# A change to a kernel

A Trainium2 kernel in raw Bass. Each change is traced through the code before it is run; then its result is given, and at the end why.

## The inputs

From the reference program:

~~~python
D_MODEL = 1024
BATCH = 1
SEQ = 128
DEPTH = 2
DEC_BATCH = 1
DEC_SEQ = 512
PAST_LEN = 128
GRID_W = 64
EPS = 1e-6
MIX_WIDTH = D_MODEL
POOL_WIDTH = D_MODEL // 4
POOL_GROUPS = 4
POOL_GROUP_DIM = POOL_WIDTH // POOL_GROUPS
POOL_WINDOWS = (2, 4, 8, 16)
GLA_HEADS = 4
GLA_DV = 64
GLA_DK = 32
GLA_WIDTH = GLA_HEADS * GLA_DV
GLA_GATE_RANK = 16
GLA_GATE_TAU = 16.0
GLA_CHUNK = 64
ATTN_HEADS = 8
ATTN_KV_HEADS = 2
ATTN_GROUP = ATTN_HEADS // ATTN_KV_HEADS
HEAD_DIM = 64
ATTN_WIDTH = ATTN_HEADS * HEAD_DIM
WINDOW = 128
ATTN_BLOCK = 128
ROPE_THETA = 10000.0
NEG_INF = -1e30
PEER_HEADS = 8
PEER_N_KEYS = 128
PEER_N_EXPERTS = PEER_N_KEYS * PEER_N_KEYS
PEER_QUERY_DIM = 128
PEER_TOPK = 16
PEER_TOKEN_BLOCK = 128
IN_SIZES = (POOL_WIDTH, GLA_HEADS * GLA_DK, GLA_HEADS * GLA_DK, GLA_WIDTH, GLA_WIDTH, GLA_GATE_RANK, GLA_GATE_RANK, ATTN_HEADS * HEAD_DIM, ATTN_KV_HEADS * HEAD_DIM, ATTN_KV_HEADS * HEAD_DIM)
IN_WIDTH = 1824
~~~

The reference program's inputs, by name, type and shape:

~~~text
x_prompt: float32 [1, 128, 1024]
x_sample: float32 [1, 512, 1024]
cache_k: float32 [1, 2, 128, 2, 64]
cache_v: float32 [1, 2, 128, 2, 64]
state_fwd: float32 [1, 2, 4, 32, 64]
state_bwd: float32 [1, 2, 4, 32, 64]
c: float32 [1, 1024]
c_ctx: float32 [1024]
w_ada: float32 [2, 1024, 6144]
b_ada: float32 [2, 6144]
norm1_g: float32 [2, 1024]
norm2_g: float32 [2, 1024]
w_in: float32 [2, 1024, 1824]
pool_w: float32 [2, 4, 64, 64]
pool_scale: float32 [2, 256]
gla_gate_w_f: float32 [2, 16, 128]
gla_gate_b_f: float32 [2, 128]
gla_gate_w_b: float32 [2, 16, 128]
gla_gate_b_b: float32 [2, 128]
gla_norm_g: float32 [2, 256]
attn_sink: float32 [2, 8]
w_out: float32 [2, 1024, 1024]
peer_wq: float32 [2, 1024, 1024]
peer_subkeys: float32 [2, 8, 2, 128, 64]
peer_u: float32 [2, 16384, 1024]
peer_v: float32 [2, 16384, 1024]
final_norm_g: float32 [1024]
~~~

## The kernel

This version passes the check below. Parts that the changes do not touch are left out, as marked.

~~~python
import numpy as np
import concourse.bass as bass
from concourse import mybir
F32 = mybir.dt.float32
BF16 = mybir.dt.bfloat16
U32 = mybir.dt.uint32
ALU = mybir.AluOpType
ACT = mybir.ActivationFunctionType
AX = mybir.AxisListType.X
P = 128
D = 1024
DEPTH = 2
KT = D // P
# ... lines 14 to 37 left out
NMOD = 6 * KT
# ... lines 39 to 48 left out
def build(nc, a, out, depth=DEPTH):
# ... lines 50 to 62 left out
    modT = sb("modT", DEPTH * 2 * NMOD)
    acols = sb("acols", DEPTH * (NMOD + 2 * KT))
# ... lines 65 to 81 left out
    modrow_d = nc.dram_tensor("modrow_d", (DEPTH, 2 * NMOD, P), F32, kind="Internal").ap()
# ... lines 83 to 96 left out
    mTs = [region(modT, q * 2 * NMOD, 2, 6, KT) for q in range(DEPTH)]
    b_cols = [region(acols, q * (NMOD + 2 * KT), 6, KT) for q in range(DEPTH)]
    n_cols = [region(acols, q * (NMOD + 2 * KT) + NMOD, 2, KT) for q in range(DEPTH)]
# ... lines 100 to 205 left out
    def ada_col(lay, v, n):
        return modT[:, (lay * 2 + v) * NMOD + n:(lay * 2 + v) * NMOD + n + 1]
# ... lines 208 to 307 left out
    for l in range(depth):
# ... lines 309 to 370 left out
        ADA_EARLY = NMOD - FIRST_MOD - sum(ADA_STEP)
# ... lines 372 to 388 left out
        with nc.Block() as block:
            @block.sync
            def _(sp):
# ... lines 392 to 424 left out
                if l == 0:
                    for i in range(2, sum(ADA_STEP)):
                        load_ada2(i)
                    sp.wait_ge(ada_used, NMOD - FIRST_MOD)
# ... lines 429 to 437 left out
                sp.dma_start(modrow_d[l], modt[0:2 * NMOD]).then_inc(stored, 16)
# ... lines 439 to 490 left out
            def _(pe):
# ... lines 492 to 538 left out
                def turn_mod():
                    free("mod")
                    pe.wait_ge(mod_ready, 1)
                    pe.transpose(ps[0:2 * NMOD, 6, 0:P], modT[:, l * 2 * NMOD:(l + 1) * 2 * NMOD], ident[:, :]).then_inc(u_mm, 1)
# ... lines 543 to 844 left out
            def _(dve):
# ... lines 846 to 852 left out
                def step_ada(s):
# ... lines 854 to 859 left out
                    if s == len(ADA_STEP) - 1:
                        if l == 0:
                            dve.wait_ge(ada_used, NMOD - FIRST_MOD)
# ... lines 863 to 865 left out
                def evac(n):
# ... lines 867 to 891 left out
                    elif n == "mod":
                        dve.tensor_copy(modt[0:2 * NMOD], ps[0:2 * NMOD, 6, 0:P]).then_inc(u_dve, 1)
# ... lines 894 to 1026 left out
                    normed_rows(dve, c)
                    for k in range(KT):
                        turned_prompt(dve, mT, k)
                dve.wait_ge(pads_ready, 5)
                for u, n in enumerate(UNITS[:EARLY_UNITS]):
                    evac(n)
                    early_ada(u)
                if l == 0:
                    dve.wait_ge(ada_used, ADA_EARLY)
                    c.wait()
                c.link(dve.tensor_scalar(nsink, nsink, -1.0, None, ALU.mult))
                for s in range(PSTEPS):
                    evac(SLOT2.get(s - 1))
                    if s == KT0_STEP + 1:
                        state_out(0)
                    if s == KT0_STEP + 2:
                        keys_out(1)
                        state_out(2)
                    if SC0_STEP <= s - 1 < SC0_STEP + NB:
                        chunk_copy(s - 1 - SC0_STEP)
                    if 1 <= s <= NPAIR:
                        denominators(s - 1)
                    if s < NPAIR:
                        head_max(s)
                    evac(SLOT1.get(s))
                    if s == KT0_STEP:
                        keys_out(0)
                    if KT0_STEP < s <= KT0_STEP + 2:
                        state_out(2 * (s - KT0_STEP) - 1)
                    if SC0_STEP <= s < SC0_STEP + NB:
                        chunk_probs(s - SC0_STEP)
                    gla_part(s)
                    if 1 <= s <= NPAIR:
                        copy_probs(s - 1)
                    step_ada(s)
        barrier()
        R2 = 2 * PH
        WO = (2, 3, 4, 0, 1)
        QUNITS = [(b, 1, 4 * i, 4, 2 + i) for b in DB for i in range(2)] + [(0, 2, 2 * i, 2, 2 + i % 2) for i in range(4)]
        OP_BANKS = (6, 2, 0, 0, 0)
        TR_BANKS = (4, 2, 2, 2, 2)
        HT_COUNT = (KT, 2 * KT, 3 * KT, 3 * KT + 2, 3 * KT + 4)
        NQ = len(QUNITS)
        Y_BANKS = (2, 3, 4, 5, 6, 7)
        qTb = region(proj, 0, NB, PH, P)
        sc2 = region(proj, 5120, R2, NKEY)
        hot = region(proj, 5120, PH, TOPK, TOPK)
        cand2 = region(proj, 5120, PH, NCAND)
        cand = region(proj, 7168, PH, NCAND)
        rise = region(proj, 7680, PH, TOPK)
        back = region(proj, 7808, PH, TOPK)
        ijU = region(proj, 7168, 2, SLOTS).bitcast(U32)
        ijF = region(proj, 7424, 2, SLOTS)
        topv = region(proj, 7968, PH, TOPK)
        posF = region(proj, 8096, PH, TOPK)
        packed = region(proj, 8224, PH, TOPK)
        zs = region(proj, 8352, PH)
        rz = region(proj, 8360, PH)
        packU = region(proj, 8224, SLOTS).bitcast(U32)
        siF = region(proj, 8368, R2, TOPK)
        siU = region(proj, 8624, R2, TOPK).bitcast(U32)
        posU = region(proj, 8624, PH, TOPK).bitcast(U32)
        sv = region(proj, 8880, R2, TOPK)
        skT = region(proj, 9136, PH, NKEY)
        scH = (region(modbc, 3 * D, PH, NKEY), region(modbc, 7 * D, PH, NKEY))
        utab = region(arena, 0, UR, KT, P)
        hidden = region(arena, UR * D, AR, ND)
        gring = region(arena, UR * D + AR * ND, GR, ND)
        vtab = region(arena, 8192, VR, D)
        wT = region(arena, 8192 + VR * D, WR, ND)
        pairs_ring = [region(rows, 2 * D, 2 * D), region(proj, 0, 2 * D), region(proj, 2 * D, 2 * D),
                      region(modbc, D, 2 * D), region(modbc, 5 * D, 2 * D)]
        BASE = len(pairs_ring)
        pairs_ring += [region(arena, 8192 + q * 2 * D, 2 * D) for q in range(4)]
        RING = len(pairs_ring)
        dots = region(rows, 4 * D, len(GB), SLOTS)
        coef = region(rows, 4 * D + NG, len(GB), SLOTS)
        ysum = [hT[:, :, q * P:(q + 1) * P] for q in range(2)]
        late_junk = region(proj, 6 * D, D)
        late_ada = [region(proj, q * D, D) for q in (7, 8)]
# ... lines 1107 to 1120 stand in the diff
        before = [max([p for p in range(n) if slots[p] == slots[n]], default=None) for n in range(NPAIRS)]
        def landings(n):
            return 16 * (landed_before[slots[n]] + slots[:n].count(slots[n]) + 1)
        def pairs_upto(j):
            return min(NPAIRS, N_U + ((NPAIRS - N_U) * (j + 1) + 119) // 120)
        def u_bank(j):
            return j % 2 if j < 6 else j % 4 if j < 32 else j % 8
        def u_prior(j):
            return max([p for p in range(j) if u_bank(p) == u_bank(j)], default=None)
        def sc_row(r):
            return scH[r // PH][:, r % PH]
        SENT0 = l * 16 * len(DB) * SLOTS
        SENT_ALL = SENT0 + 16 * len(DB) * SLOTS
        with nc.Block() as block:
            @block.sync
            def _(sp):
                def load_u(j):
                    if j >= JBLK:
                        return
                    if j == 0:
                        sp.wait_ge(wo_mm, NB - 1)
                    if j >= UR:
                        sp.wait_ge(ut_mm, j - UR + 1)
                    sp.dma_start(utab[:, j % UR], a["peer_ut"][l, j]).then_inc(ut_landed[j % UR], 16)
                def keep_hidden(j):
                    sp.wait_ge(ut_gelu, j + 1)
                    sp.dma_start(act_d[j], hidden[:, j % AR]).then_inc(act_kept[j % AR], 16)
                def load_v(j):
                    if j >= JBLK:
                        return
                    if j >= VR:
                        sp.wait_ge(vt_mm, j - VR + 1)
                    sp.dma_start(vtab[:, j % VR], a["peer_uv"][(l * NKEY + j) * P:(l * NKEY + j + 1) * P, D:2 * D]).then_inc(
                        vt_landed[j % VR], 16)
                def load_hidden(j):
                    if j >= JBLK:
                        return
                    if j >= WR:
                        sp.wait_ge(vt_mm, j - WR + 1)
                    sp.wait_ge(act_kept[j % AR], 16 * (j // AR + 1))
                    sp.dma_start(wT[:, j % WR], act_d[j]).then_inc(act_back[j % WR], 16)
                def load_g(j):
                    if j >= JBLK:
                        return
                    if j == 0:
                        sp.wait_ge(g_sent, SENT_ALL)
                    if j >= GR:
                        sp.wait_ge(ut_gated, j - GR + 1)
                    sp.dma_start(gring[:, j % GR], gate_d[l][j]).then_inc(gm_landed[j % GR], 16)
                def mod_rows(dst_m, src_m, n):
                    src = bass.AP(tensor=modrow_d.tensor, offset=l * 12 * D + src_m * D, ap=[[0, P], [6 * D, 2], [1, n * D]])
                    dst = modbc[:, :].rearrange("p (v n) -> p v n", v=2)[:, :, dst_m * D:(dst_m + n) * D]
                    return sp.dma_start(dst, src)
                def gate_row(v):
                    src = bass.AP(tensor=modrow_d.tensor, offset=(l * 12 + v * 6 + 2) * D, ap=[[0, P], [1, D]])
                    return sp.dma_start(mb[:, v, G1], src)
                def load_ada(n):
                    if n >= 2:
                        sp.wait_ge(ada_used, n - 1)
                    sp.dma_start(late_ada[n % 2], a["w_adaT"][l + 1, n]).then_inc(w_landed[n % 2], 16)
                gate_row(1).then_inc(loaded, 16)
                sp.wait_ge(loaded, 16)
                sp.dma_start(w_q, a["w_q"][l].rearrange("(k p) n -> p k n", p=P)).then_inc(wq_landed, 16)
                gate_row(0).then_inc(rows_landed, 16)
                mod_rows(SH2, 3, 2).then_inc(rows_landed, 16)
                sp.dma_start(xb[:, 0:DB[0]], (a["x"] if l == 0 else xs_d)[0:DB[0]].rearrange("b p d -> p b d")).then_inc(x_landed, 16)
                sp.dma_start(skT, a["skT"][l]).then_inc(sk_landed, 16)
                for j in range(UR):
                    load_u(j)
                sp.wait_ge(x_ready, NB)
                mod_rows(G1, 5, 1).then_inc(g2_landed, 16)
                for j in range(JBLK):
                    keep_hidden(j)
                    load_u(UR + j)
                    if l + 1 < depth:
                        if j == ADA_J[0]:
                            sp.wait_ge(routed, 2)
                            for v in range(2):
                                src = bass.AP(tensor=silu_d.tensor, offset=v * D, ap=[[0, P], [1, D]])
                                sp.dma_start(late_silu[v], src).then_inc(silu_landed, 16)
                        for n in range(NMOD):
                            if ADA_J[n] == j:
                                load_ada(n)
                    if j == JBLK - 4:
                        sp.wait_ge(row_used, N_WIDE)
# ... lines 1206 to 1217 left out
            def _(pool):
# ... lines 1219 to 1243 left out
                for i in range(len(DB) * PH):
                    scatter(i // PH, i % PH)
                    if i >= HEADS_FIRST:
                        for _ in range(PAIRS_HEAD):
# ... lines 1248 to 1253 left out
            def _(dve):
# ... lines 1255 to 1455 left out
                for n in range(N_U):
# ... lines 1457 to 1459 left out
                    if l + 1 < depth:
                        for m in range(NMOD):
                            if ADA_PAIR[m] == n:
                                late_dots(m)
                if l + 1 < depth:
                    dve.wait_ge(ada_used, NMOD)
                    c.wait()
                    ada_finish(dve, c, l + 1, 0, 2)
                done = N_U
# ... lines 1469 to 1487 left out
            def _(act):
# ... lines 1489 to 1566 left out
                for j in range(JBLK):
# ... lines 1568 to 1577 left out
                    if PAIR_J <= j < PAIR_J + N_U:
                        if j == PAIR_J:
                            act.wait_ge(routed, 1)
                        weigh(j - PAIR_J)
                for n in range(N_U, NPAIRS):
# ... lines 1583 to 1752 left out
def layout(i):
# ... lines 1754 to 1765 left out
    d["w_adaT"] = f["w_ada"].transpose(0, 2, 1).reshape(L, NMOD, P, D)
    d["acols"] = np.concatenate([np.concatenate([f["b_ada"][q].reshape(NMOD, P).T, f["norm1_g"][q].reshape(KT, P).T,
# ... lines 1768 to 1813 left out
~~~

## The check

Each version is built for the chip and then run in the instruction-level simulator with its race detector on. The run must end, and the outputs must be finite and agree with the reference within bounds. A version can fail by a data race, a semaphore race, a deadlock, NaN or inf, wrong values, a read of memory that it has not written, or a refusal by the build. The simulator fills memory that was never written with NaN and refuses most reads of bytes that still belong to an earlier tile.

## Change 1, to the kernel above

~~~diff
--- before.py
+++ after.py
@@ -1107,14 +1107,14 @@
         late_silu = [modbc[:, q:q + D] for q in (3 * D, 7 * D)]
         NPAIRS = len(GB) * SLOTS
         LAG = 2
-        PAIR_J, N_U, N_WIDE = 42, 84, 76
+        PAIR_J, N_U, N_WIDE = 64, 62, 54
         STEPS = 10
         SC_PE = {7: 3, 13: 4}
         SC_OUT = {6: 2, 12: 3, 21: 4}
         EXP_AT = {11: 1, 19: 2, 29: 3, 40: 4}
-        HEADS_FIRST, PAIRS_HEAD = 9, 5
-        ADA_PAIR = [12 + 3 * n // 2 for n in range(NMOD)]
-        ADA_J = [max(PAIR_J + ADA_PAIR[n - 2] + 4, 50) if n >= 2 else 46 for n in range(NMOD)]
+        HEADS_FIRST, PAIRS_HEAD = 24, 0
+        ADA_PAIR = [4 + 9 * n // 8 for n in range(NMOD)]
+        ADA_J = [max(PAIR_J + ADA_PAIR[n - 2] + 4, PAIR_J + 8) if n >= 2 else PAIR_J + 4 for n in range(NMOD)]
         def slot(n):
             return n % RING if n < N_WIDE else n % BASE
         slots = [slot(n) for n in range(NPAIRS)]
~~~

### Trace

1. Hunk, in order. `PAIR_J, N_U, N_WIDE` goes 42, 84, 76 to 64, 62, 54: where ACT starts `weigh`, how many pairs run in the first pass, and where the ring narrows from `RING` to `BASE`. `HEADS_FIRST, PAIRS_HEAD` goes 9, 5 to 24, 0: Pool's interleave of pair gathers with scatters. `ADA_PAIR` goes from `12 + 3*n//2` to `4 + 9*n//8`: the pair after which DVE runs `late_dots(n)`. `ADA_J` keeps `PAIR_J + ADA_PAIR[n-2] + 4`, with floors now PAIR_J+4 and PAIR_J+8: the block after which SP issues `load_ada(n)`. Touched: `late_ada[0..1]`, `w_landed`, `ada_used`, `row_used`, the pair slots. No shapes change.

2. Ranges. `NMOD` is 48. ADA_PAIR[47] = 4 + 423//8 = 56, below N_U = 62, so DVE emits all 48 `late_dots`. ADA_J[47] uses ADA_PAIR[45] = 54: 64+54+4 = 122. The last `weigh` block is 64+61 = 125. Before, those were 82 of 84, 125, and 125. Every load is still emitted provided JBLK exceeds 122, and the old schedule already reached 125. `dve.wait_ge(ada_used, NMOD)` keeps its 48 increments.

3. Ring. Are slots sound at the new switch? With 5 + 4 entries RING is 9. Pair 53 takes 53%9 = 8; pair 54 takes 54%5 = 4, last held by 49; pair 55 takes slot 0, last held by 45. `before` and `landings` are computed from `slots`, so both follow the new constants. The arena hand-over, `sp.wait_ge(row_used, N_WIDE)` at JBLK-4, keeps its distance: N_U − N_WIDE is 8 both times, and PAIR_J + N_U stays 126.

4. Pool. With PAIRS_HEAD 0, `for _ in range(PAIRS_HEAD)` makes no trip, so the gathers follow all the scatters. The lines that gather the remainder are left out. Scatters that wait on routing no longer queue behind gathers, while the gathers themselves come later. EXP_AT ends at block 40, below the new PAIR_J. No cycle shows here.

5. Silu rows. At j = ADA_J[0] = 68 SP waits `routed` 2, then writes modbc columns 3D and 7D. The pair slots in modbc are D..3D and 5D..7D, which are disjoint from them. The guard on the former scH bytes is the same `routed` wait.

6. Does each ada load still precede the DVE instruction that consumes it? SP runs `keep_hidden(j)` first, and that holds `sp.wait_ge(ut_gelu, j + 1)`; only then comes `load_ada(n)` for ADA_J[n] == j. ACT's loop places `weigh(j - PAIR_J)` at the end of block j, after the lines that by their place produce that block's gelu. So the gelu of block j stands behind `weigh(j-1-PAIR_J)` on ACT, which the Trainium skill's page on PSUM calls a strict FIFO queue.

7. Substituting j = PAIR_J + ADA_PAIR[n-2] + 4, load n stands behind weigh(ADA_PAIR[n-2] + 3). A `weigh(p)` uses the dot of pair p from DVE; its body is left out, but `dots` and `coef` and the loop over the same pair numbers point to that. DVE runs pair ADA_PAIR[n], then `late_dots(n)`, which needs the block that load n brings. The condition is therefore ADA_PAIR[n] >= ADA_PAIR[n-2] + 3.

8. Old numbers: 3*n//2 grows by exactly 3 over two steps. n = 2: pair 15, load at block 58, behind weigh(15), whose dot DVE has finished before `late_dots(2)`. The condition held with no slack.

9. New numbers: ADA_PAIR begins 4, 5, 6, 7, 8. n = 0 and 1 load at block 68, behind weigh(3); they are used after pairs 4 and 5, which is fine. n = 2 is used after pair 6, but ADA_J[2] = 64+4+4 = 72, so SP needs the gelu of block 72, behind weigh(7), which needs the dot of pair 7. DVE is held in `late_dots(2)` before pair 7. `ada_used` >= 1 is satisfied, so that wait does not cause the stop.

10. The circle: DVE waits for `w_landed[0]` second filling; SP waits in `keep_hidden`, at latest for block 72; ACT waits in weigh(7); pair 7 is behind DVE's wait. Other places agree: over two steps 9*n//8 grows by 2 mostly and by 3 sometimes, so n = 3 (pair 7, load at 73 behind weigh(8)) fails alike. A middle case, n = 8: pair 13, ADA_PAIR[6] = 10, load at block 78 behind weigh(13), which would pass; n = 2 is met first.

11. Weighing. Ranges, ring and buffers close by computed indices. The ada stream is the fault: the spacing fell below what the unchanged `+ 4` allows, and no schedule avoids it if `weigh(p)` waits on dot p. The unseen bodies of `weigh` and `late_dots` are the remaining doubt. The forecast is a deadlock in layer 0, around block 72.

Verdict before the run: it deadlocks (chance of passing: 22 in 100).

### Result

The version deadlocked.

~~~text
DeadlockException: Deadlock detected!
simulate(): machine quiescent with 7 timeline(s) still parked — deadlock:
  Core 0: ACT waits for DVE, DVE waits for SP, SP waits for ACT.
  Core 0: ACT is stuck at I-9830 (Activation, kernel.py:1539): dot_made (Sem223) is 7 and must be >= 8. DVE I-27061 (ISA, kernel.py:1390) would add 1, but comes 6 instructions after I-7614, where DVE is stuck; 504 more instructions would add to it.
  Core 0: DVE is stuck at I-7614 (EventSemaphore, just before kernel.py:210): w_landed0 (Sem121) is 16 and must be >= 32. SP I-3176 (DMACopy, kernel.py:1180) would add 16, but comes 2 instructions after I-3172, where SP is stuck; 22 more instructions would add to it.
  Core 0: SP is stuck at I-3172 (DMACopy, kernel.py:1147): ut_gelu (Sem161) is 72 and must be >= 73. ACT I-9835 (Activation, kernel.py:1533) would add 1, but comes 3 instructions after I-9830, where ACT is stuck; 183 more instructions would add to it.
  Core 0: PL is stuck at I-5589 (RegisterMove, just before kernel.py:1241): row_used (Sem165) is 5 and must be >= 6. DVE I-7621 (TensorScalarPtr, kernel.py:1400) would add 1, but comes 8 instructions after I-7614, where DVE is stuck; 506 more instructions would add to it.
  Core 0: PE is stuck at I-12243 (EventSemaphore, just before kernel.py:1653): ut_landed0 (Sem126) is 304 and must be >= 320. SP I-3174 (DMACopy, kernel.py:1144) would add 16, but comes 1 instruction after I-3172, where SP is stuck; 44 more instructions would add to it.
~~~

## Trying a fix

Steps 9 and 10 found it: `dot_made` 7 of 8 is ACT's weigh(7), `w_landed0` 16 of 32 DVE's wait for load 2, `ut_gelu` 72 of 73 SP's block 72. The `+ 4` must shrink to 3; the floor `PAIR_J + 8` alone also forces 72, so it becomes 7.

~~~diff
--- before.py
+++ after.py
@@ -1115,5 +1115,5 @@
         HEADS_FIRST, PAIRS_HEAD = 24, 0
         ADA_PAIR = [4 + 9 * n // 8 for n in range(NMOD)]
-        ADA_J = [max(PAIR_J + ADA_PAIR[n - 2] + 4, PAIR_J + 8) if n >= 2 else PAIR_J + 4 for n in range(NMOD)]
+        ADA_J = [max(PAIR_J + ADA_PAIR[n - 2] + 3, PAIR_J + 7) if n >= 2 else PAIR_J + 4 for n in range(NMOD)]
         def slot(n):
             return n % RING if n < N_WIDE else n % BASE
~~~

Load n now stands behind weigh(ADA_PAIR[n-2] + 2). Since 9*n//8 grows by at least 2 over two steps, that pair is never later than ADA_PAIR[n]; load 2 moves to block 71, behind weigh(6), whose dot is made. Load 47 moves to block 121, before the `row_used` wait at JBLK-4. The `ada_used` guard stays. The remaining risk is a fault in the second pass or in the unseen gather lines, which the stop hid. Chance of passing: 85 in 100.

The patched version passed the check.

The run confirms that the patched version ends and agrees with the reference in the check; it was not run on a chip. The patch cures the fault and keeps every other line of the change. Loads from n = 2 on are issued one block earlier, and no wait is added. Where two steps of `ADA_PAIR` grow by 2, no slack remains. The floor `PAIR_J + 7` equals load 2's block, so it raises no load's block.

## Why change 1 failed

The result that holds back load n may be no later than the pair after which DVE waits for that load: `ADA_PAIR[n - 2]` plus the lead, less 1, must not exceed `ADA_PAIR[n]`. It comes from the code's order and the message. The old `3 * n // 2`, exactly 3 over two steps, protected the `+ 4`. A chip would hang too (not run): the waits are real semaphores.

The trace in hindsight. The forecast was right. Steps 6 to 10 decided it, and step 9 named the very load, pair and block that the message shows. Step 7 rested on the left-out body of `weigh`; ACT's wait for `dot_made` confirms it. Step 6 inferred the gelu's place before `weigh` in block j, and the count agrees: `ut_gelu` is 72, so the gelu of block 71 was done when ACT stopped in weigh(7) of that block. Step 9 took `late_dots` to wait for its landing from unseen lines; DVE's wait on `w_landed0` settles it. Step 4 left Pool's remaining gathers open; Pool is stuck on `row_used`, which the held DVE would increment. The patched version passed with the Pool, ring and pair constants of the change left in place, so the check found no second fault behind this one.

To carry over. When a schedule's density changes, recheck each fixed lead and floor in a formula built on it: the block that issues a load must not stand behind a later result of the engine that waits for that load.
